# MLA latent RMS norm moved from the latents to the eviction of the up-projections, with the latent transposes and waits rescheduled

A Trainium2 kernel in raw Bass, reviewed for correctness before it was run.

## The reference

~~~python
import jax, jax.numpy as jnp
from jax import lax
import numpy as np
D_MODEL = 2048
BATCH = 1
SEQ = 256
DEPTH = 2
HEAD_DIM = 128
N_SB_HEADS = D_MODEL // (2 * HEAD_DIM)
N_FOX_HEADS = D_MODEL // (2 * HEAD_DIM)
SB_WIDTH = N_SB_HEADS * HEAD_DIM
FOX_WIDTH = N_FOX_HEADS * HEAD_DIM
IN_WIDTH = 3 * SB_WIDTH + 3 * FOX_WIDTH + N_FOX_HEADS
N_MLA_HEADS = 16
Q_LORA_RANK = 512
KV_LORA_RANK = 512
QK_NOPE_DIM = 128
QK_ROPE_DIM = 64
QK_HEAD_DIM = QK_NOPE_DIM + QK_ROPE_DIM
V_HEAD_DIM = 128
DOWN_WIDTH = Q_LORA_RANK + KV_LORA_RANK + QK_ROPE_DIM
D_FF = 4 * D_MODEL
BLOCK_Q = 128
ROPE_THETA = 10000.0
EPS = 1e-6
FORGET_BIAS_CENTER = 3.0
N_EVEN = (DEPTH + 1) // 2
N_ODD = DEPTH // 2
kernel_name = "hybrid_stickbreak_fox_mla_sqrelu"
def rmsnorm(x, g):
    x32 = x.astype(jnp.float32)
    y = x32 * lax.rsqrt(jnp.mean(x32 * x32, axis=-1, keepdims=True) + EPS)
    return (y * g.astype(jnp.float32)).astype(x.dtype)
def to_heads(t, n_heads):
    b, s, _ = t.shape
    return t.reshape(b, s, n_heads, -1).transpose(0, 2, 1, 3)
def query_blocks(q):
    b, h, s, d = q.shape
    return q.reshape(b, h, s // BLOCK_Q, BLOCK_Q, d).transpose(2, 0, 1, 3, 4)
def merge_blocks(o):
    nb, b, h, bq, d = o.shape
    return o.transpose(1, 0, 3, 2, 4).reshape(b, nb * bq, h * d)
def stick_breaking_attention(q, k, v):
    s = q.shape[2]
    scale = q.shape[-1] ** -0.5
    key_pos = jnp.arange(s)
    def one_block(args):
        qb, q0 = args
        z = jnp.einsum('bhqd,bhkd->bhqk', qb, k,
                       preferred_element_type=jnp.float32) * scale
        q_pos = q0 + jnp.arange(BLOCK_Q)
        strict = key_pos[None, :] < q_pos[:, None]
        log_beta = jax.nn.log_sigmoid(z)
        log_one_minus = jnp.where(strict, jax.nn.log_sigmoid(-z), 0.0)
        suffix = lax.cumsum(log_one_minus, axis=3, reverse=True) - log_one_minus
        w = jnp.where(strict, jnp.exp(log_beta + suffix), 0.0)
        return jnp.einsum('bhqk,bhkd->bhqd', w.astype(v.dtype), v,
                          preferred_element_type=jnp.float32).astype(v.dtype)
    starts = jnp.arange(s // BLOCK_Q, dtype=jnp.int32) * BLOCK_Q
    return merge_blocks(lax.map(one_block, (query_blocks(q), starts)))
def causal_softmax_attention(q, k, v, log_decay_cum=None):
    s = q.shape[2]
    scale = q.shape[-1] ** -0.5
    key_pos = jnp.arange(s)
    def one_block(args):
        qb, q0 = args
        logits = jnp.einsum('bhqd,bhkd->bhqk', qb, k,
                            preferred_element_type=jnp.float32) * scale
        if log_decay_cum is not None:
            f_q = lax.dynamic_slice_in_dim(log_decay_cum, q0, BLOCK_Q, axis=2)
            logits = logits + f_q[..., :, None] - log_decay_cum[..., None, :]
        q_pos = q0 + jnp.arange(BLOCK_Q)
        causal = key_pos[None, :] <= q_pos[:, None]
        p = jax.nn.softmax(jnp.where(causal, logits, -jnp.inf), axis=-1)
        return jnp.einsum('bhqk,bhkd->bhqd', p.astype(v.dtype), v,
                          preferred_element_type=jnp.float32).astype(v.dtype)
    starts = jnp.arange(s // BLOCK_Q, dtype=jnp.int32) * BLOCK_Q
    return merge_blocks(lax.map(one_block, (query_blocks(q), starts)))
def apply_rope(t, positions):
    half = t.shape[-1] // 2
    inv_freq = ROPE_THETA ** (-jnp.arange(half, dtype=jnp.float32) / half)
    ang = positions.astype(jnp.float32)[:, None, :, None] * inv_freq
    cos, sin = jnp.cos(ang), jnp.sin(ang)
    t32 = t.astype(jnp.float32)
    t1, t2 = t32[..., :half], t32[..., half:]
    return jnp.concatenate([t1 * cos - t2 * sin, t2 * cos + t1 * sin], axis=-1).astype(t.dtype)
def sb_fox_mixer(h, w_in, b_f, fox_q_g, fox_k_g, w_o):
    proj = h @ w_in
    cuts = np.cumsum([SB_WIDTH] * 3 + [FOX_WIDTH] * 3)
    q_sb, k_sb, v_sb, q_fx, k_fx, v_fx, f_logit = jnp.split(proj, cuts, axis=-1)
    o_sb = stick_breaking_attention(to_heads(q_sb, N_SB_HEADS),
                                    to_heads(k_sb, N_SB_HEADS),
                                    to_heads(v_sb, N_SB_HEADS))
    log_f = jax.nn.log_sigmoid(f_logit.astype(jnp.float32) + b_f.astype(jnp.float32))
    log_f_cum = jnp.cumsum(log_f, axis=1).transpose(0, 2, 1)
    q_f = rmsnorm(to_heads(q_fx, N_FOX_HEADS), fox_q_g)
    k_f = rmsnorm(to_heads(k_fx, N_FOX_HEADS), fox_k_g)
    o_fx = causal_softmax_attention(q_f, k_f, to_heads(v_fx, N_FOX_HEADS), log_f_cum)
    return jnp.concatenate([o_sb, o_fx], axis=-1) @ w_o
def mla_mixer(h, positions, w_down, q_a_g, kv_a_g, w_uq, w_ukv, q_g, k_g, w_o):
    b, s, _ = h.shape
    down = h @ w_down
    c_q, c_kv, k_pe = jnp.split(down, [Q_LORA_RANK, Q_LORA_RANK + KV_LORA_RANK], axis=-1)
    c_q = rmsnorm(c_q, q_a_g)
    c_kv = rmsnorm(c_kv, kv_a_g)
    q = to_heads(c_q @ w_uq, N_MLA_HEADS)
    kv = to_heads(c_kv @ w_ukv, N_MLA_HEADS)
    k_nope, v = kv[..., :QK_NOPE_DIM], kv[..., QK_NOPE_DIM:]
    k_pe = jnp.broadcast_to(k_pe[:, None], (b, N_MLA_HEADS, s, QK_ROPE_DIM))
    k = jnp.concatenate([k_nope, k_pe], axis=-1)
    q = rmsnorm(q, q_g)
    k = rmsnorm(k, k_g)
    q = jnp.concatenate([q[..., :QK_NOPE_DIM], apply_rope(q[..., QK_NOPE_DIM:], positions)], axis=-1)
    k = jnp.concatenate([k[..., :QK_NOPE_DIM], apply_rope(k[..., QK_NOPE_DIM:], positions)], axis=-1)
    o = causal_softmax_attention(q, k, v)
    return o @ w_o
def squared_relu_mlp(h, w_up, w_down):
    a = jnp.square(jax.nn.relu(h @ w_up))
    return a @ w_down
def setup_inputs(seed: int = 0) -> dict:
    key = jax.random.key(seed)
    ks = jax.random.split(key, 24)
    def dense(k, shape, fan_in):
        return jax.random.normal(k, shape, jnp.float32) * (fan_in ** -0.5)
    def gain(k, shape):
        return 1.0 + 0.02 * jax.random.normal(k, shape, jnp.float32)
    x = jax.random.normal(ks[0], (BATCH, SEQ, D_MODEL), jnp.float32)
    offsets = jax.random.randint(ks[1], (BATCH, 1), 0, 2048, dtype=jnp.int32)
    positions = offsets + jnp.arange(SEQ, dtype=jnp.int32)[None, :]
    return {
        "x": x,
        "positions": positions,
        "ln_mix_g": gain(ks[2], (DEPTH, D_MODEL)),
        "ln_mlp_g": gain(ks[3], (DEPTH, D_MODEL)),
        "sf_w_in": dense(ks[4], (N_EVEN, D_MODEL, IN_WIDTH), D_MODEL),
        "sf_b_f": FORGET_BIAS_CENTER + 0.1 * jax.random.normal(ks[5], (N_EVEN, N_FOX_HEADS), jnp.float32),
        "fox_q_g": gain(ks[6], (N_EVEN, HEAD_DIM)),
        "fox_k_g": gain(ks[7], (N_EVEN, HEAD_DIM)),
        "sf_w_o": dense(ks[8], (N_EVEN, SB_WIDTH + FOX_WIDTH, D_MODEL), SB_WIDTH + FOX_WIDTH),
        "mla_w_down": dense(ks[9], (N_ODD, D_MODEL, DOWN_WIDTH), D_MODEL),
        "mla_q_a_g": gain(ks[10], (N_ODD, Q_LORA_RANK)),
        "mla_kv_a_g": gain(ks[11], (N_ODD, KV_LORA_RANK)),
        "mla_w_uq": dense(ks[12], (N_ODD, Q_LORA_RANK, N_MLA_HEADS * QK_HEAD_DIM), Q_LORA_RANK),
        "mla_w_ukv": dense(ks[13], (N_ODD, KV_LORA_RANK, N_MLA_HEADS * (QK_NOPE_DIM + V_HEAD_DIM)), KV_LORA_RANK),
        "mla_q_g": gain(ks[14], (N_ODD, QK_HEAD_DIM)),
        "mla_k_g": gain(ks[15], (N_ODD, QK_HEAD_DIM)),
        "mla_w_o": dense(ks[16], (N_ODD, N_MLA_HEADS * V_HEAD_DIM, D_MODEL), N_MLA_HEADS * V_HEAD_DIM),
        "mlp_w_up": dense(ks[17], (DEPTH, D_MODEL, D_FF), D_MODEL),
        "mlp_w_down": dense(ks[18], (DEPTH, D_FF, D_MODEL), D_FF),
    }
def reference(x, positions, ln_mix_g, ln_mlp_g, sf_w_in, sf_b_f, fox_q_g, fox_k_g, sf_w_o,
              mla_w_down, mla_q_a_g, mla_kv_a_g, mla_w_uq, mla_w_ukv, mla_q_g, mla_k_g,
              mla_w_o, mlp_w_up, mlp_w_down):
    for layer in range(DEPTH):
        i = layer // 2
        h = rmsnorm(x, ln_mix_g[layer])
        if layer % 2 == 0:
            x = x + sb_fox_mixer(h, sf_w_in[i], sf_b_f[i], fox_q_g[i], fox_k_g[i], sf_w_o[i])
        else:
            x = x + mla_mixer(h, positions, mla_w_down[i], mla_q_a_g[i], mla_kv_a_g[i],
                              mla_w_uq[i], mla_w_ukv[i], mla_q_g[i], mla_k_g[i], mla_w_o[i])
        h = rmsnorm(x, ln_mlp_g[layer])
        x = x + squared_relu_mlp(h, mlp_w_up[layer], mlp_w_down[layer])
    return x
_drawn_inputs = setup_inputs
def setup_inputs(seed=0):
    import zlib
    import numpy as np
    out = dict(_drawn_inputs(seed))
    spreads = {}
    factors = {'ln_mix_g': 3.981,
     'sf_b_f': 40.848,
     'fox_q_g': 8.0,
     'fox_k_g': 8.0,
     'mla_q_a_g': 8.0,
     'mla_kv_a_g': 8.0,
     'mla_q_g': 8.0,
     'mla_k_g': 8.0}
    for name, (base, spread) in spreads.items():
        noise = np.random.default_rng([zlib.crc32(name.encode()), seed]).standard_normal(out[name].shape)
        drawn = base * np.exp(spread * noise) if base else spread * noise
        out[name] = __import__('jax').numpy.asarray(drawn.astype(out[name].dtype))
    for name, factor in factors.items():
        out[name] = (out[name] * factor).astype(out[name].dtype)
    return out
~~~

## The kernel before

This version passed the check below.

Parts that the change does not touch are left out, as marked.

~~~python
from contextlib import ExitStack
import math
import numpy as np
import concourse.bass as bass
from concourse import mybir
F32 = mybir.dt.float32
F32R = mybir.dt.float32r
I32 = mybir.dt.int32
ALU = mybir.AluOpType
ACT = mybir.ActivationFunctionType
AX_X = mybir.AxisListType.X
P = 128
T = 256
TT = T // P
D = 2048
KT = D // P
HD = 128
NHG = 8
D_FF = 8192
NB = D_FF // D
RANK = 512
NOPE, ROPE = 128, 64
HALF = ROPE // 2
QKD = NOPE + ROPE
EPS = 1e-6
THETA = 10000.0
NEG = -1e30
SB_SCALE = HD ** -0.5
MLA_SCALE = QKD ** -0.5
N = 512
AHEAD = 4
SLOTS = 4
COL_GROUPS = ((0, 1), (2, 3))
GROUPS = 4
CKV = (RANK + ROPE) // 2
# ... lines 36 to 59 left out
FAST_QUADS = 0, 1, 3, 4, 6, 7
PLAIN_QUADS = 2, 5
U_BUFFER = 0, 1, 2, 3, 0, 1
BLOCK_PIECES = 32 + 8 + 4 * len(FAST_QUADS) + 2 * len(PLAIN_QUADS) + 8
# ... lines 64 to 67 left out
P_END = P_MLP1 + NB * BLOCK_PIECES
# ... lines 69 to 113 left out
PIECES = all_pieces()
LAST_OF = {PIECES[n][1]: n for n in sorted(PIECES) if PIECES[n][0] in ("raw", "b22")}
# ... lines 116 to 122 left out
SHAPES = {**pieces_of(MIX0, P_MIX0), **pieces_of(MIX1, P_MIX1)}
# ... lines 124 to 134 left out
LATENT = {"ckva": (0, 0, CKV), "ckvb": (0, CKV, RANK - CKV), "cq": (1, 0, RANK)}
UP0, UP1 = 0, 4 * NB
ADDED_WO0, ADDED_MLP0, ADDED_WO1, ADDED_MLP1 = 0, 4, 4 + 4 * NB, 8 + 4 * NB
DOWN_BANK = (4, 6, 0, 2)
LAST_TURNS = tuple(quad_at(8) + j for j in (3, 5, 7))
LAST_TURN_BANK = 0, 4, 6
GAIN_COL = (0, 32, 16, 48)
FIRST = KT // 2
HALVED = 3
NORM_ADDED = (0, ADDED_WO0, ADDED_MLP0 + 4 * (NB - 1), ADDED_WO1)
# ... lines 145 to 150 left out
def plan_steps():
# ... lines 152 to 178 left out
    at(10, ("rows", "q0"))
    at(11, ("angles", 0))
    at(AT0["q2"] + 3, ("cum", 0))
    at(13, ("sines", 0))
    for o in (AT0["o0"], AT1["o0"]):
        for c in range(3):
            at(o + 8 * (c + 1) + 2, ("turn_x", c))
    at(AT1["ckva"] + 2, ("turn_x", 3))
    at(AT1["ckva"] + 5, ("norm_rows", 0))
    at(AT1["cq"] + 3, ("turn_c", 0))
    at(AT1["cq"] + 5, ("turn_c", 1))
    at(AT1["ukv0"], ("turn_c", 2), ("turn_c", 3))
    for g in range(8):
        b = [AT1[f"ukv{g + i}"] if g + i < 8 else AT1["o0"] for i in range(2)]
        k, q, ropes = (16 + 3 * g + i for i in range(3))
        if g < 7:
            at(b[1] + 1, ("turn", k))
            at(b[1] + 2, ("turn", q))
            at(b[1] + 3, ("turn", ropes))
    for g in range(6):
        b = [AT1[f"ukv{g + i}"] if g + i < 8 else AT1["o0"] + 4 * (g + i - 8) for i in range(4)]
        h = 16 + 2 * g
        at(b[2] + 1, ("scores", h))
# ... lines 202 to 204 left out
        at(b[3] + 1, ("out", h + 1))
    o = AT1["o0"]
    at(o, ("scores", 28), ("turn", 37))
    at(o + 1, ("turn", 38), ("scores", 29))
# ... lines 209 to 211 left out
    at(o + 5, ("probs", 31), ("out", 30), ("out", 31))
    for at_, chunks in ((AT0, MIX0), (AT1, MIX1)):
        for name, kind, loads in chunks:
            if name == "q0":
# ... lines 216 to 230 left out
STEPS = plan_steps()
def steps_after(n):
    return STEPS.get(n, [])
def build(nc, x, positions, ln_mix_g, ln_mlp_g, sf_w_in, sf_b_f, fox_q_g, fox_k_g, sf_w_o,
# ... lines 235 to 238 left out
    with ExitStack() as ctx:
        def sb(name, shape, dt=F32):
            return ctx.enter_context(nc.sbuf_tensor(name, shape, dt))
        def sem(name):
            return ctx.enter_context(nc.semaphore(name))
# ... lines 244 to 248 left out
        with nc.sbuf_tensor("sd_nat", [P, 4, 2, P], F32R) as sd_nat:
            pass
        nat = sb("nat", [P, 2, TT, N])
        with nc.sbuf_tensor("mix_r", [P, 8192], F32R) as mix_r:
            pass
        mix = sb("mix", [P, 8192])
        with nc.sbuf_tensor("heads_r", [P, 7, 3 * P], F32R) as heads_r:
            pass
        heads = sb("heads", [P, 7, 3 * P])
        with nc.sbuf_tensor("side_r", [P, 2, T], F32R) as side_r:
# ... lines 259 to 261 left out
        with nc.sbuf_tensor("sd_last", [P, 4, 2, P], F32R) as sd_last:
# ... lines 263 to 270 left out
        q_gain = sb("q_gain", [P, 2])
        rope_g = sb("rope_g", [P, 2, ROPE])
        b_f = sb("b_f", [P, NHG])
        fl = sb("fl", [P, 3, TT, NHG])
        log_f = sb("log_f", [P, TT, NHG])
        pos_i = sb("pos_i", [P, TT], I32)
        pos_f = sb("pos_f", [P, TT])
        inv_freq = sb("inv_freq", [P, HALF])
        rope_c = sb("rope_c", [P, 2, TT, ROPE])
        rope_s = sb("rope_s", [P, 2, TT, ROPE])
        kpe_ss = sb("kpe_ss", [P, TT])
        st = sb("st", [P, 4, 8])
        ss_x = sb("ss_x", [P, TT])
        ss_c = sb("ss_c", [P, TT, 4])
        r2_tok = sb("r2_tok", [P, TT])
        r_tok = sb("r_tok", [P, TT])
        mx = sb("mx", [P, 2, 2])
        nmx = sb("nmx", [P, 2, 2])
        row_sum = sb("row_sum", [P, 2, 2])
        row_inv = sb("row_inv", [P, 2, 2])
        qT = mix[:, 0:2048].rearrange("p (b h t) -> p b h t", b=2, h=4)
        kT = mix[:, 2048:4096].rearrange("p (b h t) -> p b h t", b=2, h=4)
        v_tok = mix[:, 4096:6144].rearrange("p (b s n) -> p b s n", b=2, s=TT)
        qT1 = mix[:, 0:1024].rearrange("p (b h t) -> p b h t", b=2, h=2)
        kT1 = mix[:, 1024:2048].rearrange("p (b h t) -> p b h t", b=2, h=2)
        rT1 = mix[:, 2048:2560].rearrange("p (b t) -> p b t", b=2)
        kv_tok = mix[:, 3072:6144].rearrange("p (b s h w n) -> p b s h w n", b=3, s=TT, h=2, w=2)
        q_tok = mix[:, 6144:6912].rearrange("p (s h n) -> p s h n", s=TT, h=2)
        k_tok = mix[:, 6912:7424].rearrange("p (s h n) -> p s h n", s=TT, h=2)
        q_rot = mix[:, 7424:7936].rearrange("p (w s h n) -> p w s h n", w=2, s=TT, h=2)
        k_rot = mix[:, 7936:8192].rearrange("p (s h n) -> p s h n", s=TT, h=2)
        o_buf = nat[:, 1, :, T:2 * T]
        sq_tok = nat[:, 0].rearrange("p s n -> p (s n)")[:, 0:4 * QKD].rearrange("p (m n) -> p m n", m=4)
        gain_in = nat[0:32, 0, 0, 0:P], nat[0:44, 0, 1, 0:P]
        sd = mix_r[:, 0:4096].rearrange("p (q i s t) -> p q i s t", q=4, i=4, s=2)
        cum_i, cum_j = mix_r[:, 7168:7424], mix[:, 7424:7680]
        log_f4 = mix[:, 7680:7936].rearrange("p (s b n) -> p s b n", s=TT, b=4)
        pick = mix[:, 7936:7944]
        kpe = side[:, 0].rearrange("p (s n) -> p s n", s=TT)
        kpe_r = side[:, 1].rearrange("p (s n) -> p s n", s=TT)
        kpe_t = side[:, 2].rearrange("p (s n) -> p s n", s=TT)
        ang = heads[:, 2, 0:2 * TT * HALF].rearrange("p (w s n) -> p w s n", w=2, s=TT)
        trig_n = heads[:, 3, 0:TT * HALF].rearrange("p (s n) -> p s n", s=TT)
        trig = heads[:, 4, 0:2 * TT * HALF].rearrange("p (w s n) -> p w s n", w=2, s=TT)
# ... lines 315 to 329 left out
        psum = ctx.enter_context(nc.psum_tensor("psum", [P, 8, N], F32))
        SCORES, PROBS, OUT, TURN = psum[:, 4], psum[:, 5], psum[:, 6], psum[:, 7]
# ... lines 332 to 343 left out
        r_ready = sem("r_ready")
        rows_read, cols_read = sem("rows_read"), sem("cols_read")
        right_read = sem("right_read")
        consts = sem("consts")
        const_step = sem("const_step")
        x_turned, h_hi = sem("x_turned"), sem("h_hi")
        gains_turned, gains_ready = sem("gains_turned"), sem("gains_ready")
        y_done, y_hi = sem("y_done"), sem("y_hi")
        split_done = sem("split_done")
        x_added = sem("x_added")
        sq_done = sem("sq_done")
        rows_stat, rows_ln = sem("rows_stat"), sem("rows_ln")
        squared = sem("squared")
        normed = sem("normed")
        trig_args, trig_done, rope_ready = sem("trig_args"), sem("trig_done"), sem("rope_ready")
        logf_in, logf_abs, logf_ln, logf_ready = sem("logf_in"), sem("logf_abs"), sem("logf_ln"), sem("logf_ready")
        turned, turn_read = sem("turned"), sem("turn_read")
        c_turned, c_hi, c_ready = sem("c_turned"), sem("c_hi"), sem("c_ready")
        q_scaled, q_roped = sem("q_scaled"), sem("q_roped")
        pool_step = sem("pool_step")
        scores_done, scores_read = sem("scores_done"), sem("scores_read")
        cum_done, cum_hi, cum_ready, decay_ready = sem("cum_done"), sem("cum_hi"), sem("cum_ready"), sem("decay_ready")
        max_ready = sem("max_ready")
        exp_done = sem("exp_done")
# ... lines 368 to 380 left out
        def raw_piece(n):
# ... lines 382 to 389 left out
            return raw[:, load % SLOTS, half * size:(half + 1) * size]
        def half_piece(n, which):
            kts, width = shape_of(n)
            return halves[:, n % SLOTS, which, 0:N if PIECES[n][0] == "b22" else flat(kts, width)]
# ... lines 394 to 477 left out
        def _(pool):
# ... lines 479 to 503 left out
            for n in range(NHG):
                if n >= 2:
                    pool.wait_ge(scores_done, NHG + n - 1)
                pool.tensor_scalar(side_r[:, n % 2], cum_j, pick[:, n:n + 1], None, ALU.mult).then_inc(decay_ready, 1)
            def u_blocks(layer, b0, m):
                q = FAST_QUADS[m]
# ... lines 510 to 551 left out
            for g in range(8):
                pool.wait_ge(rows_read, ROWS1[f"uq{g}"] + 1)
                for tt in range(TT):
                    q = q_tok[:, tt, :, NOPE:QKD]
# ... lines 556 to 578 left out
        def _(act):
# ... lines 580 to 597 left out
            powers = [0]
            def power(m):
                powers[0] += 1
                act.wait_ge(rows_stat, powers[0])
# ... lines 602 to 642 left out
            split_hi(2)
            def evict(dst, src, scale=None):
                if scale is None:
                    return nc.scalar.copy(dst, src)
                return nc.scalar.activation(dst, src, ACT.Copy, scale=scale)
            def square_rows(pairs):
                for src, junk, total, scale in pairs:
                    ins = nc.scalar.activation(junk, src, ACT.Square, accum_out=total,
                                               **({} if scale is None else {"scale": scale}))
                ins.then_inc(squared, 1)
            def rows(name, last_piece, no):
                wide_rows(name, last_piece, no).then_inc(rows_read, 1)
                if name == "v1b":
                    act.wait_ge(logf_in, 1)
                    own(nc.scalar.activation(fl[:, 2], fl[:, 1], ACT.Abs))
                    own(nc.scalar.activation(fl[:, 0], fl[:, 2], ACT.Exp, scale=-1.0))
                    nc.scalar.activation(fl[:, 2], fl[:, 0], ACT.Ln, bias=1.0).then_inc(logf_ln, 1)
                if name in ("q2", "k2", "q3", "k3"):
                    power(8)
                elif name in ("ckvb", "cq"):
                    power(TT)
                elif name[:2] == "uq" and name != "uq7":
                    power(8)
            def late_squares(no):
                act.wait_ge(rows_read, no + 1)
                square_rows([(q_tok[:, tt, e], sq_tok[:, 2 * tt + e], st[:, 0, 2 * tt + e:1 + 2 * tt + e], None)
                             for tt in range(TT) for e in range(2)])
                power(8)
            def wide_rows(name, last_piece, no):
                act.wait_ge(pieces_used, last_piece + 1)
                act.wait_ge(r_ready, 1 + (no >= len(ROWS0)))
                banks = [psum[:, rows_bank(no) + tt] for tt in range(TT)]
                if name in LATENT:
                    cols = LATENT[name][2]
                    part = TT if name == "ckvb" else 0
                    square_rows([(banks[tt][:, 0:cols], mix[:, 7168 + tt * N:7168 + tt * N + cols],
                                  st[:, 0, part + tt:part + tt + 1], r_tok[:, tt:tt + 1]) for tt in range(TT)])
                elif name[:3] == "ukv":
                    square_rows([(banks[tt][:, 2 * e * HD:2 * e * HD + NOPE], nat[:, 1, tt, e * NOPE:(e + 1) * NOPE],
                                  st[:, 0, 4 + 2 * tt + e:5 + 2 * tt + e], None) for tt in range(TT) for e in range(2)])
                elif name[:2] == "uq":
                    if int(name[2]):
                        act.wait_ge(turned, 16 + 3 * int(name[2]))
                    if name != "uq7":
                        square_rows([(banks[tt][:, e * QKD:(e + 1) * QKD], sq_tok[:, 2 * tt + e],
                                      st[:, 0, 2 * tt + e:1 + 2 * tt + e], None) for tt in range(TT) for e in range(2)])
                elif name in ("q2", "k2", "q3", "k3"):
                    square_rows([(banks[tt][:, e * HD:(e + 1) * HD], mix[:, 6144 + (4 * tt + e) * HD:6144 + (4 * tt + e + 1) * HD],
                                  st[:, 0, 4 * tt + e:4 * tt + e + 1], r_tok[:, tt:tt + 1]) for tt in range(TT) for e in range(4)])
                for tt in range(TT):
                    r = r_tok[:, tt:tt + 1]
                    if name[0] in "qk":
                        ins = evict(nat[:, "qk".index(name[0]), tt], banks[tt], r)
                    elif name in ("v1a", "v1b"):
                        half = name == "v1b"
                        ins = evict(v_tok[:, 1, tt, half * N // 2:(half + 1) * N // 2], banks[tt][:, 0:N // 2], r)
                        if half:
                            ins = evict(fl[:, 0, tt], banks[tt][:, N // 2:N // 2 + NHG], r)
                    elif name[0] == "v":
                        ins = evict(v_tok[:, int(name[1]) % 2, tt], banks[tt], r)
                    elif name in LATENT:
                        which, col, cols = LATENT[name]
                        ins = evict(nat[:, which, tt, col:col + cols], banks[tt][:, 0:cols], r)
                        if name == "ckvb":
                            ins = evict(kpe[:, tt], banks[tt][:, cols:cols + ROPE], r)
                    elif name[:3] == "ukv":
                        ins = evict(kv_tok[:, int(name[3]) % 3, tt].rearrange("p h w n -> p (h w n)"), banks[tt])
                    else:
                        ins = evict(q_tok[:, tt].rearrange("p h n -> p (h n)"), banks[tt][:, 0:2 * QKD])
                return ins
            def cum():
                act.wait_ge(cum_done, 1)
                nc.scalar.copy(cum_i, TURN[:, 0:T]).then_inc(cum_hi, 1)
            def turn(t):
                if t < 16:
                    act.wait_ge(turned, t + 1)
                    g, what, half = t // 4, (t % 4) // 2, t % 2
                    dst = (qT, kT)[what][:, g % 2, 2 * half:2 * half + 2]
                    scale = ((SB_SCALE, None), (q_gain[:, 0:1], gains[:, 65:66]))[g // 2][what]
                    evict(dst, TURN.rearrange("p (h t) -> p h t", h=2), scale).then_inc(turn_read, 1)
            def turn_c(n):
                act.wait_ge(c_turned, n + 1)
                for i in range(2):
# ... lines 726 to 762 left out
            def mixer(chunks, start, rows_no, norm):
                n = start
                for name, kind, loads in chunks:
                    for j in range(2 * len(loads)):
                        for what, arg in steps_after(n):
                            if what == "split":
                                split_hi(n + AHEAD)
                            elif what == "split_first":
                                split_hi(arg)
                            elif what == "turn_x":
                                if arg == 3:
                                    turned_x(norm - 1, 3, DOWN_BANK[3])
                                else:
                                    turned_x(norm, arg, out_bank(arg))
                            elif what == "rows":
                                rows(arg, n, rows_no[arg])
                            elif what == "squares":
                                late_squares(rows_no[arg])
                            elif what == "first_r":
                                power(TT)
                            elif what == "square_x":
                                square_x(arg)
                            elif what == "first_x":
                                first_x(arg)
                            elif what == "sines":
                                act.wait_ge(trig_args, 1)
                                nc.scalar.activation(trig, ang, ACT.Sin).then_inc(trig_done, 1)
                                act.preload_act_table_set("natural_log_exp_and_others")
# ... lines 791 to 794 left out
                            elif what == "norm_rows":
                                power(TT)
                            else:
                                {"turn": turn, "turn_c": turn_c, "scores": scores, "probs": probs,
                                 "out": head_out}[what](arg)
                        n += 1
            def token_sums_hi(no, i):
# ... lines 802 to 837 left out
        def _(dve):
# ... lines 839 to 848 left out
            stats = [0]
            def power(m, inv_count):
                v.tensor_scalar(st[:, 1, 0:m], st[:, 0, 0:m], inv_count, EPS, ALU.mult, ALU.add).then_inc(rows_stat, 1)
                stats[0] += 1
# ... lines 853 to 894 left out
            def other_gains():
                dve.wait_ge(gains_turned, 2)
                own(v.tensor_copy(gains[:, 32:76], psum[:, 7, 0:44]))
                v.tensor_scalar(q_gain[:, 0:1], gains[:, 64:65], SB_SCALE, None, ALU.mult)
                v.tensor_scalar(q_gain[:, 1:2], gains[:, 74:75], MLA_SCALE, None, ALU.mult).then_inc(gains_ready, 1)
            def first_x(s):
                dve.wait_ge(first_hi, s + 1)
# ... lines 902 to 923 left out
            def first_r():
                dve.wait_ge(act_step, 2)
                own(v.tensor_copy(st[:, 0, 0:TT], ss_x[:]))
                power(TT, 1.0 / D)
                v.tensor_tensor(r_tok[:], st[:, 3, 0:TT], st[:, 2, 0:TT], ALU.mult).then_inc(r_ready, 1)
            def cum():
                rows_of = [slice(32 * b, 32 * b + 32) for b in range(4)]
# ... lines 931 to 933 left out
                v.tensor_tensor(cum_i[rows_of[1]], TURN[rows_of[1], 0:T], cum_i[rows_of[1]].bitcast(F32), ALU.subtract)
                v.tensor_scalar(cum_j[rows_of[2]], cum_i[rows_of[2]].bitcast(F32), -1.0, None, ALU.mult)
                own(v.tensor_tensor(cum_j[rows_of[3]], cum_i[rows_of[3]].bitcast(F32), TURN[rows_of[3], 0:T], ALU.subtract))
                v.tensor_scalar(cum_i[64:P], cum_j[64:P], 0.0, 1.0, ALU.mult, ALU.add).then_inc(cum_ready, 1)
            normed_no = [0]
            def rows(name, no):
                if name == "v1b":
                    dve.wait_ge(rows_read, no + 1)
                    bias = b_f[:].unsqueeze(1).broadcast_to([P, TT, NHG])
                    v.tensor_tensor(fl[:, 1], fl[:, 0], bias, ALU.add).then_inc(logf_in, 1)
                    dve.wait_ge(logf_in, 1)
# ... lines 945 to 948 left out
                    dve.wait_ge(logf_ready, 1)
                    v.tensor_copy(log_f4[:, :, :, 0:NHG], log_f[:].unsqueeze(2).broadcast_to([P, TT, 4, NHG]))\
                     .then_inc(logf_ready, 1)
                elif name in ("q2", "k2", "q3", "k3"):
                    w = nat[:, "qk".index(name[0])].rearrange("p s (h n) -> p (s h) n", n=HD)
                    dve.wait_ge(squared, 1 + ("q2", "k2", "q3", "k3").index(name))
                    power(8, 1.0 / HD)
                    dve.wait_ge(rows_read, no + 1)
                    own(v.tensor_tensor(st[:, 3], st[:, 3], st[:, 2], ALU.mult))
                    v.tensor_tensor(w, w, st[:, 3].unsqueeze(2).broadcast_to([P, 8, HD]), ALU.mult)\
                     .then_inc(normed, 1)
                    normed_no[0] += 1
                    dve.wait_ge(normed, normed_no[0])
                elif name in ("ckvb", "cq"):
                    w = nat[:, ("ckvb", "cq").index(name)]
                    dve.wait_ge(squared, 6 + (name == "cq"))
                    if name == "ckvb":
                        own(v.tensor_tensor(st[:, 0, 0:TT], st[:, 0, 0:TT], st[:, 0, TT:2 * TT], ALU.add))
                    power(TT, 1.0 / RANK)
                    own(v.tensor_tensor(st[:, 3, 0:TT], st[:, 3, 0:TT], st[:, 2, 0:TT], ALU.mult))
                    dve.wait_ge(rows_read, no + 1)
                    v.tensor_tensor(w, w, st[:, 3, 0:TT].unsqueeze(2).broadcast_to([P, TT, N]), ALU.mult)\
                     .then_inc(normed, 1)
                    normed_no[0] += 1
                    dve.wait_ge(normed, normed_no[0])
                    if name == "ckvb":
                        own(v.tensor_tensor(kpe_t, kpe, kpe, ALU.mult))
                        own(v.tensor_reduce(kpe_ss[:], kpe_t, AX_X, ALU.add))
                        v.tensor_tensor(kpe_r, kpe, rope_c[:, 1], ALU.mult)
                        v.tensor_tensor(kpe_t[:, :, 0:HALF], kpe[:, :, HALF:ROPE], rope_s[:, 1, :, 0:HALF], ALU.mult)
                        own(v.tensor_tensor(kpe_t[:, :, HALF:ROPE], kpe[:, :, 0:HALF], rope_s[:, 1, :, HALF:ROPE], ALU.mult))
                        own(v.tensor_tensor(kpe_r, kpe_r, kpe_t, ALU.add))
                elif name[:2] == "uq":
                    g = int(name[2])
                    q = q_tok.rearrange("p s h n -> p (s h) n")
                    dve.wait_ge(squared, 7 + 2 * g + 2)
                    own(v.tensor_tensor(st[:, 0, 4:8].rearrange("p (s h) -> p s h", s=TT),
                                        st[:, 0, 4:8].rearrange("p (s h) -> p s h", s=TT),
                                        kpe_ss[:].unsqueeze(2).broadcast_to([P, TT, 2]), ALU.add))
                    power(8, 1.0 / QKD)
                    v.tensor_tensor(st[:, 3], st[:, 3], st[:, 2], ALU.mult).then_inc(rk_ready, 1)
                    dve.wait_ge(rk_ready, g + 1)
                    dve.wait_ge(rows_read, no + 1)
                    rk = st[:, 3, 4:8].rearrange("p (s h) -> p s h", s=TT).unsqueeze(3)
                    v.tensor_tensor(k_tok, kv_tok[:, g % 3, :, :, 0], rk.broadcast_to([P, TT, 2, NOPE]), ALU.mult)\
                     .then_inc(k_scaled, 1)
                    q = q[:, :, 0:NOPE]
                    v.tensor_tensor(q, q, st[:, 3, 0:4].unsqueeze(2).broadcast_to([P, 4, NOPE]), ALU.mult)\
                     .then_inc(q_scaled, 1)
            def norm_rows():
                dve.wait_ge(sq_done, 8)
                own(v.tensor_reduce(st[:, 0, 0:TT], ss_c[:], AX_X, ALU.add))
                power(TT, 1.0 / D)
                v.tensor_tensor(r_tok[:], st[:, 3, 0:TT], st[:, 2, 0:TT], ALU.mult).then_inc(r_ready, 1)
            def turn(t):
                dve.wait_ge(turned, t + 1)
                g, what = (t - 16) // 3, (t - 16) % 3
                src = TURN.rearrange("p (h t) -> p h t", h=2)
                if what == 2:
                    v.tensor_copy(rT1[:, g % 2], src[:, 0])
                    for e in range(2):
                        own_rows = slice(e * ROPE, (e + 1) * ROPE)
                        ins = v.tensor_copy(kr_pad[own_rows, g % 2, e], src[own_rows, 1])
                else:
                    ins = v.tensor_scalar((kT1, qT1)[what][:, g % 2], src, (gains[:, 75:76], q_gain[:, 1:2])[what], None,
                                          ALU.mult)
                ins.then_inc(turn_read, 1)
            def turn_c(n):
                dve.wait_ge(c_hi, n + 1)
                for i in range(2):
# ... lines 1019 to 1021 left out
                    ins = v.scalar_tensor_tensor(out=tile[:, 1], in0=psum[:, 7 - n % 2, i * T:(i + 1) * T],
                                                 scalar=gains[:, col:col + 1], in1=tile[:, 0].bitcast(F32),
                                                 op0=ALU.mult, op1=ALU.subtract)
                ins.then_inc(c_ready, 1)
            def scores(n, piece):
                b = n % 2
# ... lines 1028 to 1036 left out
                else:
# ... lines 1038 to 1042 left out
                    dve.wait_ge(scores_read, n + 1)
                    v.tensor_scalar(nmx[:, b], mx[:, b], -1.0, None, ALU.mult).then_inc(max_ready, 1)
                    split_lo(piece)
                    dve.wait_ge(exp_done, n + 1)
# ... lines 1047 to 1062 left out
            def mixer(chunks, start, rows_no, norm):
                n = start
                for name, kind, loads in chunks:
                    for j in range(2 * len(loads)):
# ... lines 1067 to 1077 left out
                        for what, arg in steps:
# ... lines 1079 to 1081 left out
                            elif what == "split_first":
                                split_lo(arg)
                            elif what == "scores":
                                scores(arg, n + AHEAD)
                            elif what == "rows":
                                rows(arg, rows_no[arg])
                            elif what == "turn_x":
                                if arg == 3:
                                    h_split(norm - 1, 3, DOWN_BANK[3])
                                else:
                                    h_split(norm, arg, out_bank(arg))
                            elif what == "first_x":
                                first_x(arg)
                            elif what == "gains":
                                other_gains()
                            elif what == "angles":
                                angles()
                            elif what == "sines":
                                rope_tables()
                            elif what == "first_r":
                                first_r()
                            elif what == "cum":
                                cum()
                            elif what == "norm_rows":
                                norm_rows()
                            elif what == "turn":
                                if arg >= 16:
                                    turn(arg)
                            elif what not in ("square_x", "squares"):
                                {"turn_c": turn_c, "probs": probs, "out": head_out}[what](arg)
                        n += 1
            def inverse_square(layer):
                dve.wait_ge(sq_done, 4 + 8 * layer)
                own(v.tensor_reduce(st[:, 0, 0:TT], ss_c[:], AX_X, ALU.add))
                own(v.tensor_scalar(st[:, 1, 0:TT], st[:, 0, 0:TT], 1.0 / D, EPS, ALU.mult, ALU.add))
                own(v.reciprocal(r2_tok[:], st[:, 1, 0:TT]))
# ... lines 1118 to 1251 left out
        def _(pe):
# ... lines 1253 to 1351 left out
            def turn(t):
                if t < 16:
# ... lines 1354 to 1356 left out
                    if g < 2:
                        pe.wait_ge(rows_read, 3 * g + what + 1)
                    else:
                        pe.wait_ge(normed, 2 * (g - 2) + what + 1)
                    srcs = [nat[:, what, tt, (2 * half + e) * HD:(2 * half + e + 1) * HD] for e in range(2) for tt in range(TT)]
                else:
                    g, what = (t - 16) // 3, (t - 16) % 3
# ... lines 1364 to 1366 left out
                    else:
                        w = (k_tok, q_tok)[what]
                        srcs = [w[:, tt, e, 0:NOPE] for e in range(2) for tt in range(TT)]
                if t:
                    pe.wait_ge(turn_read, t)
                for i, s in enumerate(srcs):
                    ins = nc.tensor.transpose(TURN[:, i * P:(i + 1) * P], s, ident[:])
                ins.then_inc(turned, 1)
            def turn_c(n):
                pe.wait_ge(normed, 5 + n // 2)
                if n >= 2:
                    pe.wait_ge(c_ready, n - 1)
                w = nat[:, n // 2]
                for i in range(2):
                    for tt in range(TT):
                        k = 2 * (n % 2) + i
                        ins = nc.tensor.transpose(psum[:, 7 - n % 2, i * T + tt * P:i * T + (tt + 1) * P],
                                                  w[:, tt, k * P:(k + 1) * P], ident[:])
                ins.then_inc(c_turned, 1)
# ... lines 1386 to 1431 left out
            def head_out(n):
# ... lines 1433 to 1443 left out
                if n < 16:
                    g, e = n // 4, n % 4
                    pe.wait_ge(rows_read, ROWS0["v1b" if g == 1 else f"v{g}"] + 1)
                    vs = [v_tok[:, g % 2, tt, e * HD:(e + 1) * HD] for tt in range(TT)]
                else:
# ... lines 1449 to 1452 left out
            def mixer(chunks, start, rows_no, splits0, heads0, norm):
                n = start
                for name, kind, loads in chunks:
                    count = 2 * len(loads)
                    latent = name[:2] in ("uk", "uq")
                    total = 4 if latent else KT
                    if kind != "cols":
                        no = rows_no[name]
                        if no >= 2:
                            pe.wait_ge(rows_read, no - 1)
                        if name == "ckva":
                            pe.wait_ge(split_done, splits0 + 1)
                    else:
                        c = int(name[1])
                        if c < 2:
                            pe.wait_ge(rows_read, (len(ROWS0) if heads0 == 0 else len(ROWS0) + len(ROWS1)) - 1 + c)
                        else:
                            pe.wait_ge(split_done, splits0 + 4 + c - 1)
                    for j in range(count):
# ... lines 1472 to 1475 left out
                            n += 1
                            continue
                        pe.wait_ge(lo_done, n + 1)
                        if kind == "cols":
                            if c == 0:
                                pe.wait_ge(out_ready, heads0 + 2 * j + 2)
                            last = piece_rows(n, j * kts, total, out_bank(c), lambda k, s: a[:, k, s])
                        elif latent:
                            src = 0 if name[:3] == "ukv" else 4
                            pe.wait_ge(c_ready, 2 if src == 0 else 4)
                            last = piece_rows(n, j * kts, total, rows_bank(no), lambda k, s, src=src: latent_tile(src + k)[:, s])
                        else:
                            if norm == 1:
                                pe.wait_ge(first_split, min(FIRST, kts * (j + 1) // 2))
                            else:
                                pe.wait_ge(split_done, splits0 + min(4, (kts * (j + 1) + 3) // 4))
                            last = piece_rows(n, j * kts, total, rows_bank(no), lambda k, s: h[:, k, s])
                        last.then_inc(pieces_used, 1)
                        for what, arg in steps_after(n):
                            if what == "turn_x":
                                if arg == 3:
                                    pe.wait_ge(x_added, NORM_ADDED[norm - 1] + 4)
                                    turn_x(3, DOWN_BANK[3])
                                else:
                                    pe.wait_ge(x_added, NORM_ADDED[norm] + arg + 1)
                                    turn_x(arg, out_bank(arg))
                            elif what == "first_x":
                                first_x(arg)
                            elif what == "gains":
                                other_gains()
                            elif what == "cum":
                                cum()
                            elif what in ("turn", "turn_c", "scores", "probs", "out"):
                                {"turn": turn, "turn_c": turn_c, "scores": scores, "probs": probs,
                                 "out": head_out}[what](arg)
                        n += 1
            def product(bank, x_hi, x_lo, n, half, start, stop):
# ... lines 1513 to 1541 left out
            def mlp_block(layer, b0):
# ... lines 1543 to 1561 left out
                for c in (0, 3):
                    if c == 0:
                        pe.wait_ge(cols_read, up0 + 3)
                    else:
                        pe.wait_ge(cols_read, up0 + 4)
                        for q in range(8):
                            if q in FAST_QUADS:
                                pe.wait_ge(sd_ready, 6 * no + FAST_QUADS.index(q) + 1)
                                fast_quad(base + quad_at(q), q, added0 + 1)
                            else:
# ... lines 1572 to 1597 left out
_INS = ["x", "positions", "ln_mix_g", "ln_mlp_g", "sf_w_in", "sf_b_f", "fox_q_g", "fox_k_g", "sf_w_o",
        "mla_w_down", "mla_q_a_g", "mla_kv_a_g", "mla_w_uq", "mla_w_ukv", "mla_q_g", "mla_k_g",
        "mla_w_o", "mlp_w_up", "mlp_w_down"]
def kernel(**inputs):
# ... lines 1602 to 1607 left out
    for name in _INS:
        arr = _np.ascontiguousarray(inputs[name])
        arrays[f"in_{name}"] = arr
        args.append(nc.dram_tensor(f"in_{name}", arr.shape, _mybir.dt.from_np(arr.dtype), kind="ExternalInput").ap())
    out = nc.dram_tensor("out_x", (1, T, D), F32, kind="ExternalOutput").ap()
# ... lines 1613 to 1616 left out
~~~

## The change

The latents c_kv and c_q are no longer normalised in place before they are transposed. They are transposed as evicted, and the per-token inverse RMS is computed beside that into `s_c`. It is applied as the ACT scale when the `ukv` and `uq` products leave PSUM, which is valid because a per-token factor commutes with the matmul. This takes the square, power and DVE multiply chain off the path to the transposes, so `turn_c` can run earlier and the first latent pieces can start as soon as their own two tiles are ready.

~~~diff
--- before.py
+++ after.py
@@ -184,11 +184,13 @@
         for c in range(3):
             at(o + 8 * (c + 1) + 2, ("turn_x", c))
     at(AT1["ckva"] + 2, ("turn_x", 3))
     at(AT1["ckva"] + 5, ("norm_rows", 0))
-    at(AT1["cq"] + 3, ("turn_c", 0))
-    at(AT1["cq"] + 5, ("turn_c", 1))
+    at(AT1["cq"] + 1, ("turn_c", 0))
+    at(AT1["cq"] + 2, ("turn_c", 1))
+    at(AT1["cq"] + 4, ("latent_scale", 0))
     at(AT1["ukv0"], ("turn_c", 2), ("turn_c", 3))
+    at(AT1["uq0"], ("latent_scale", 1))
     for g in range(8):
         b = [AT1[f"ukv{g + i}"] if g + i < 8 else AT1["o0"] for i in range(2)]
         k, q, ropes = (16 + 3 * g + i for i in range(3))
         if g < 7:
@@ -281,8 +283,9 @@
         kpe_ss = sb("kpe_ss", [P, TT])
         st = sb("st", [P, 4, 8])
         ss_x = sb("ss_x", [P, TT])
         ss_c = sb("ss_c", [P, TT, 4])
+        s_c = sb("s_c", [P, 2, TT])
         r2_tok = sb("r2_tok", [P, TT])
         r_tok = sb("r_tok", [P, TT])
         mx = sb("mx", [P, 2, 2])
         nmx = sb("nmx", [P, 2, 2])
@@ -354,8 +357,9 @@
         sq_done = sem("sq_done")
         rows_stat, rows_ln = sem("rows_stat"), sem("rows_ln")
         squared = sem("squared")
         normed = sem("normed")
+        scale_ready = sem("scale_ready")
         trig_args, trig_done, rope_ready = sem("trig_args"), sem("trig_done"), sem("rope_ready")
         logf_in, logf_abs, logf_ln, logf_ready = sem("logf_in"), sem("logf_abs"), sem("logf_ln"), sem("logf_ready")
         turned, turn_read = sem("turned"), sem("turn_read")
         c_turned, c_hi, c_ready = sem("c_turned"), sem("c_hi"), sem("c_ready")
@@ -658,12 +662,15 @@
                     own(nc.scalar.activation(fl[:, 0], fl[:, 2], ACT.Exp, scale=-1.0))
                     nc.scalar.activation(fl[:, 2], fl[:, 0], ACT.Ln, bias=1.0).then_inc(logf_ln, 1)
                 if name in ("q2", "k2", "q3", "k3"):
                     power(8)
-                elif name in ("ckvb", "cq"):
-                    power(TT)
                 elif name[:2] == "uq" and name != "uq7":
                     power(8)
+            def latent_scale(which):
+                act.wait_ge(rows_read, ROWS1[("ckvb", "cq")[which]] + 1)
+                square_rows([(nat[:, which, tt], mix[:, 7168 + tt * N:7168 + (tt + 1) * N], st[:, 0, tt:tt + 1], None)
+                             for tt in range(TT)])
+                power(TT)
             def late_squares(no):
                 act.wait_ge(rows_read, no + 1)
                 square_rows([(q_tok[:, tt, e], sq_tok[:, 2 * tt + e], st[:, 0, 2 * tt + e:1 + 2 * tt + e], None)
                              for tt in range(TT) for e in range(2)])
@@ -671,22 +678,24 @@
             def wide_rows(name, last_piece, no):
                 act.wait_ge(pieces_used, last_piece + 1)
                 act.wait_ge(r_ready, 1 + (no >= len(ROWS0)))
                 banks = [psum[:, rows_bank(no) + tt] for tt in range(TT)]
-                if name in LATENT:
-                    cols = LATENT[name][2]
-                    part = TT if name == "ckvb" else 0
-                    square_rows([(banks[tt][:, 0:cols], mix[:, 7168 + tt * N:7168 + tt * N + cols],
-                                  st[:, 0, part + tt:part + tt + 1], r_tok[:, tt:tt + 1]) for tt in range(TT)])
-                elif name[:3] == "ukv":
-                    square_rows([(banks[tt][:, 2 * e * HD:2 * e * HD + NOPE], nat[:, 1, tt, e * NOPE:(e + 1) * NOPE],
-                                  st[:, 0, 4 + 2 * tt + e:5 + 2 * tt + e], None) for tt in range(TT) for e in range(2)])
+                if name[:3] == "ukv":
+                    if name == "ukv0":
+                        act.wait_ge(scale_ready, 1)
+                    junk = mix[:, 7168:8192].rearrange("p (s n) -> p s n", s=TT) if name == "ukv0" else nat[:, 1]
+                    square_rows([(banks[tt][:, 2 * e * HD:2 * e * HD + NOPE], junk[:, tt, e * NOPE:(e + 1) * NOPE],
+                                  st[:, 0, 4 + 2 * tt + e:5 + 2 * tt + e], s_c[:, 0, tt:tt + 1])
+                                 for tt in range(TT) for e in range(2)])
                 elif name[:2] == "uq":
-                    if int(name[2]):
+                    if name == "uq0":
+                        act.wait_ge(scale_ready, 2)
+                    else:
                         act.wait_ge(turned, 16 + 3 * int(name[2]))
                     if name != "uq7":
                         square_rows([(banks[tt][:, e * QKD:(e + 1) * QKD], sq_tok[:, 2 * tt + e],
-                                      st[:, 0, 2 * tt + e:1 + 2 * tt + e], None) for tt in range(TT) for e in range(2)])
+                                      st[:, 0, 2 * tt + e:1 + 2 * tt + e], s_c[:, 1, tt:tt + 1])
+                                     for tt in range(TT) for e in range(2)])
                 elif name in ("q2", "k2", "q3", "k3"):
                     square_rows([(banks[tt][:, e * HD:(e + 1) * HD], mix[:, 6144 + (4 * tt + e) * HD:6144 + (4 * tt + e + 1) * HD],
                                   st[:, 0, 4 * tt + e:4 * tt + e + 1], r_tok[:, tt:tt + 1]) for tt in range(TT) for e in range(4)])
                 for tt in range(TT):
@@ -705,11 +714,13 @@
                         ins = evict(nat[:, which, tt, col:col + cols], banks[tt][:, 0:cols], r)
                         if name == "ckvb":
                             ins = evict(kpe[:, tt], banks[tt][:, cols:cols + ROPE], r)
                     elif name[:3] == "ukv":
-                        ins = evict(kv_tok[:, int(name[3]) % 3, tt].rearrange("p h w n -> p (h w n)"), banks[tt])
+                        ins = evict(kv_tok[:, int(name[3]) % 3, tt].rearrange("p h w n -> p (h w n)"), banks[tt],
+                                    s_c[:, 0, tt:tt + 1])
                     else:
-                        ins = evict(q_tok[:, tt].rearrange("p h n -> p (h n)"), banks[tt][:, 0:2 * QKD])
+                        ins = evict(q_tok[:, tt].rearrange("p h n -> p (h n)"), banks[tt][:, 0:2 * QKD],
+                                    s_c[:, 1, tt:tt + 1])
                 return ins
             def cum():
                 act.wait_ge(cum_done, 1)
                 nc.scalar.copy(cum_i, TURN[:, 0:T]).then_inc(cum_hi, 1)
@@ -777,8 +788,10 @@
                             elif what == "rows":
                                 rows(arg, n, rows_no[arg])
                             elif what == "squares":
                                 late_squares(rows_no[arg])
+                            elif what == "latent_scale":
+                                latent_scale(arg)
                             elif what == "first_r":
                                 power(TT)
                             elif what == "square_x":
                                 square_x(arg)
@@ -958,31 +971,12 @@
                     v.tensor_tensor(w, w, st[:, 3].unsqueeze(2).broadcast_to([P, 8, HD]), ALU.mult)\
                      .then_inc(normed, 1)
                     normed_no[0] += 1
                     dve.wait_ge(normed, normed_no[0])
-                elif name in ("ckvb", "cq"):
-                    w = nat[:, ("ckvb", "cq").index(name)]
-                    dve.wait_ge(squared, 6 + (name == "cq"))
-                    if name == "ckvb":
-                        own(v.tensor_tensor(st[:, 0, 0:TT], st[:, 0, 0:TT], st[:, 0, TT:2 * TT], ALU.add))
-                    power(TT, 1.0 / RANK)
-                    own(v.tensor_tensor(st[:, 3, 0:TT], st[:, 3, 0:TT], st[:, 2, 0:TT], ALU.mult))
-                    dve.wait_ge(rows_read, no + 1)
-                    v.tensor_tensor(w, w, st[:, 3, 0:TT].unsqueeze(2).broadcast_to([P, TT, N]), ALU.mult)\
-                     .then_inc(normed, 1)
-                    normed_no[0] += 1
-                    dve.wait_ge(normed, normed_no[0])
-                    if name == "ckvb":
-                        own(v.tensor_tensor(kpe_t, kpe, kpe, ALU.mult))
-                        own(v.tensor_reduce(kpe_ss[:], kpe_t, AX_X, ALU.add))
-                        v.tensor_tensor(kpe_r, kpe, rope_c[:, 1], ALU.mult)
-                        v.tensor_tensor(kpe_t[:, :, 0:HALF], kpe[:, :, HALF:ROPE], rope_s[:, 1, :, 0:HALF], ALU.mult)
-                        own(v.tensor_tensor(kpe_t[:, :, HALF:ROPE], kpe[:, :, 0:HALF], rope_s[:, 1, :, HALF:ROPE], ALU.mult))
-                        own(v.tensor_tensor(kpe_r, kpe_r, kpe_t, ALU.add))
                 elif name[:2] == "uq":
                     g = int(name[2])
                     q = q_tok.rearrange("p s h n -> p (s h) n")
-                    dve.wait_ge(squared, 7 + 2 * g + 2)
+                    dve.wait_ge(squared, 8 + 2 * g)
                     own(v.tensor_tensor(st[:, 0, 4:8].rearrange("p (s h) -> p s h", s=TT),
                                         st[:, 0, 4:8].rearrange("p (s h) -> p s h", s=TT),
                                         kpe_ss[:].unsqueeze(2).broadcast_to([P, TT, 2]), ALU.add))
                     power(8, 1.0 / QKD)
@@ -994,8 +988,19 @@
                      .then_inc(k_scaled, 1)
                     q = q[:, :, 0:NOPE]
                     v.tensor_tensor(q, q, st[:, 3, 0:4].unsqueeze(2).broadcast_to([P, 4, NOPE]), ALU.mult)\
                      .then_inc(q_scaled, 1)
+            def latent_scale(which):
+                dve.wait_ge(squared, 5 + 2 * which)
+                power(TT, 1.0 / RANK)
+                v.tensor_tensor(s_c[:, which], st[:, 3, 0:TT], st[:, 2, 0:TT], ALU.mult).then_inc(scale_ready, 1)
+                if which == 0:
+                    own(v.tensor_tensor(kpe_t, kpe, kpe, ALU.mult))
+                    own(v.tensor_reduce(kpe_ss[:], kpe_t, AX_X, ALU.add))
+                    v.tensor_tensor(kpe_r, kpe, rope_c[:, 1], ALU.mult)
+                    v.tensor_tensor(kpe_t[:, :, 0:HALF], kpe[:, :, HALF:ROPE], rope_s[:, 1, :, 0:HALF], ALU.mult)
+                    own(v.tensor_tensor(kpe_t[:, :, HALF:ROPE], kpe[:, :, 0:HALF], rope_s[:, 1, :, HALF:ROPE], ALU.mult))
+                    own(v.tensor_tensor(kpe_r, kpe_r, kpe_t, ALU.add))
             def norm_rows():
                 dve.wait_ge(sq_done, 8)
                 own(v.tensor_reduce(st[:, 0, 0:TT], ss_c[:], AX_X, ALU.add))
                 power(TT, 1.0 / D)
@@ -1103,8 +1108,10 @@
                             elif what == "cum":
                                 cum()
                             elif what == "norm_rows":
                                 norm_rows()
+                            elif what == "latent_scale":
+                                latent_scale(arg)
                             elif what == "turn":
                                 if arg >= 16:
                                     turn(arg)
                             elif what not in ("square_x", "squares"):
@@ -1372,9 +1379,9 @@
                 for i, s in enumerate(srcs):
                     ins = nc.tensor.transpose(TURN[:, i * P:(i + 1) * P], s, ident[:])
                 ins.then_inc(turned, 1)
             def turn_c(n):
-                pe.wait_ge(normed, 5 + n // 2)
+                pe.wait_ge(rows_read, ROWS1[("ckvb", "cq")[n // 2]] + 1)
                 if n >= 2:
                     pe.wait_ge(c_ready, n - 1)
                 w = nat[:, n // 2]
                 for i in range(2):
@@ -1481,9 +1488,9 @@
                                 pe.wait_ge(out_ready, heads0 + 2 * j + 2)
                             last = piece_rows(n, j * kts, total, out_bank(c), lambda k, s: a[:, k, s])
                         elif latent:
                             src = 0 if name[:3] == "ukv" else 4
-                            pe.wait_ge(c_ready, 2 if src == 0 else 4)
+                            pe.wait_ge(c_ready, src // 2 + j + 1)
                             last = piece_rows(n, j * kts, total, rows_bank(no), lambda k, s, src=src: latent_tile(src + k)[:, s])
                         else:
                             if norm == 1:
                                 pe.wait_ge(first_split, min(FIRST, kts * (j + 1) // 2))
~~~

## The check

The check is the build for the chip, then a run in the instruction-level simulator with its race detector on. The run must end, and the outputs must be finite and agree with the reference within bounds. The ways it can end:

A. it passes
B. a data race: two accesses to the same memory (SBUF, PSUM or DRAM) that nothing orders, a PSUM bank conflict among them
C. a semaphore race: a wait that different increments can meet, or an increment or clear that is not ordered with a wait and can change what the wait sees
D. deadlock or hang: instructions wait on each other for ever, whether the build finds the cycle, the simulator stops, or the run times out
E. NaN or inf turns up in an output or on the way
F. wrong values: finite, but they differ from the reference by more than the check allows
G. a read of memory that was never written or still holds another tile's data, or an access out of bounds
H. the build refuses the kernel: no space, an operand or instruction that the hardware rules do not allow, or a check of the builder such as low-precision accumulation
I. the chip stops the program with an error

## The review, before the run

**Algebra.** The gain is applied per partition after the transpose. The token factor is applied by `evict(..., s_c[:, 0, tt:tt + 1])` for `ukv`, which covers k_nope and v, and by `s_c[:, 1, ...]` for `uq`. The squares that feed the q and k norms carry the same scale. `kpe` is still evicted with `r` alone, as the reference requires. `latent_scale` squares all 512 columns of `nat[:, which, tt]`, already scaled by `r`, and divides by RANK. The hi/lo split is relative, so unnormalised latents lose nothing.

**Count of `squared`.** Layer 0 gives 4. Then come latent_scale(0) = 5, ukv0 = 6, latent_scale(1) = 7, uq0 = 8, ukv1 = 9 and uq1 = 10. The late squares of uq7 give 22. The waits `5 + 2 * which` and `8 + 2 * g` match (8 + 14 = 22). This needs rows(ukv0) before step `AT1["uq0"]`. The old plan needed rows(cq) before the `turn_c(2)` step at `ukv0`, so rows run no later than a chunk's last piece.

**Count of `power`.** Both engines call it in the order norm_rows, latent_scale(0), latent_scale(1), uq0, with sizes TT, TT, TT, 8. `normed` now stops at 4, and its remaining visible PE wait asks for at most 4.

**`c_ready`.** `turn_c(n)` covers tiles 2n and 2n+1. A piece holds two k-tiles, so `src // 2 + j + 1` gives 1, 2 for `ukv` and 3, 4 for `uq`.

**Deadlock.** PE at cq+1 waits for `rows_read` of ckvb, which ACT does at the end of ckvb. That is before any `split_hi` that needs PE to pass cq+1. rows(ukv0) waits for `scale_ready` 1, produced at cq+4. rows(uq0) waits for 2, produced one step earlier. ACT and DVE meet in `latent_scale` at the same step, as they already do in `norm_rows`.

**`st`.** latent_scale(1) overwrites `st[:, 0, 0:2]` after ukv0 has waited for `scale_ready` 1. uq0 overwrites `st[:, 0, 0:4]` after `scale_ready` 2. The ukv0 sums in columns 4:8 are untouched by the power(TT) in between.

**`nat`.** nat[:, 1] must survive until latent_scale(1), so the ukv0 junk moved to `mix[:, 7168:8192]`. ukv1 writes nat[:, 1] only after ACT passed `scale_ready` 2 and PE's transposes, through `pieces_used`. `sq_tok` overwrites nat[:, 0] in rows(uq0), long after turn_c(0) and turn_c(1).

**PSUM.** Banks 7 and 6 alternate, and turn_c(2) and turn_c(3) wait for `c_ready` 1 and 2. The earlier turn_x contents were split before the last ckva pieces could run, through the `split_done` waits. The first layer-1 use of TURN comes at ukv1+1.

**`kpe`.** DVE reads it after `squared` 5. ACT issues that increment only after it has waited for the ckvb eviction. `kpe_ss` and `kpe_r` are finished before rows(uq0) signals `rk_ready`.

**Later users of mix 7168:8192.** `k_tok`, `q_rot` and `k_rot` are first written after `rows_read` of uq0, which follows all three junk writers on ACT.

**Least trust.** The ukv0 junk (7168:7424 and 7680:7936) and the latent_scale(1) junk overlap. Between them ACT waits only for `rows_read` of cq, which does not cover ukv0, and, in `split_hi`, for `raw_loaded` and `pieces_used`, which do not cover it either. Only ACT's program order separates the two writes. Nobody reads these bytes, and the Trainium skill's page on ScalarE's and PSUM's queues calls ACT strict FIFO. The hazard that its VectorE page measures is a read after write, not a second write. A detector that ignores program order within an engine would still report this pair. The overlap of the `latent_scale(0)` and ukv0 junk is ordered by a wait (`scale_ready` 1), so that reading cannot be dismissed.

**Smaller doubts.** The hidden `latent_tile` could share storage with `h`. With tile k on h[k], cq pieces 0 and 1 have consumed h[0..3] by cq+1, so the earlier turn_c would still be safe. `s_c` adds 16 bytes per partition.

Chances: A 0.68, B 0.18, C 0.01, D 0.05, E 0.01, F 0.03, G 0.01, H 0.02, I 0.01.

Forecast: A

## The result

The version failed with a data race.

~~~text
RaceCondition: Single-core race (core 0)
WRITE(mix) without proper synchronization with prior op WRITE(mix) which is Activation instruction #787, but this WRITE is only synchronized with Activation instructions through #783.
Prior Instruction I-3110 : ACT Activation wait:S[scale_ready]>=1 out=[dt.float32@mix_set+7168:[[8192, 128], [1, 128]], dt.float32@st_set+4:[[32, 128], [1, 1]]] in=[dt.float32@psum_set+1024:[[4096, 128], [1, 128]], 0, dt.float32@s_c_set:[[4, 128], [1, 1]], 0] func=ActivationFunctionType.Square 
Current Instruction I-3120 : ACT Activation wait:S[rows_read]>=16 out=[dt.float32@mix_set+7168:[[8192, 128], [1, 512]], dt.float32@st_set:[[32, 128], [1, 1]]] in=[dt.float32@nat_set+1024:[[2048, 128], [1, 512]], 0, 1, 0] func=ActivationFunctionType.Square 
~~~

## The repair

A later version passed the same check. Against the failing version:

~~~diff
--- before.py
+++ after.py
@@ -660,19 +660,19 @@
                     act.wait_ge(logf_in, 1)
                     own(nc.scalar.activation(fl[:, 2], fl[:, 1], ACT.Abs))
                     own(nc.scalar.activation(fl[:, 0], fl[:, 2], ACT.Exp, scale=-1.0))
                     nc.scalar.activation(fl[:, 2], fl[:, 0], ACT.Ln, bias=1.0).then_inc(logf_ln, 1)
                 if name in ("q2", "k2", "q3", "k3"):
                     power(8)
                 elif name[:2] == "uq" and name != "uq7":
                     power(8)
             def latent_scale(which):
-                act.wait_ge(rows_read, ROWS1[("ckvb", "cq")[which]] + 1)
+                act.wait_ge(rows_read, ROWS1[("ckvb", "ukv0")[which]] + 1)
                 square_rows([(nat[:, which, tt], mix[:, 7168 + tt * N:7168 + (tt + 1) * N], st[:, 0, tt:tt + 1], None)
                              for tt in range(TT)])
                 power(TT)
             def late_squares(no):
                 act.wait_ge(rows_read, no + 1)
                 square_rows([(q_tok[:, tt, e], sq_tok[:, 2 * tt + e], st[:, 0, 2 * tt + e:1 + 2 * tt + e], None)
                              for tt in range(TT) for e in range(2)])
                 power(8)
             def wide_rows(name, last_piece, no):
~~~

## Why

The two racing writes are both ACT squares whose element-wise output is thrown away. The new `wide_rows` moves the `ukv0` junk to `mix[:, 7168:8192]`, written by `junk[:, tt, e * NOPE:(e + 1) * NOPE]`. With NOPE = 128 and rows of 512, the four squares cover 7168:7296, 7296:7424, 7680:7808 and 7808:7936. The new `latent_scale` writes `mix[:, 7168 + tt * N:7168 + (tt + 1) * N]`, that is 7168:7680 and 7680:8192, so it covers all four.

The tool names exactly this pair. The prior write starts at `mix_set+7168`, is 128 wide, sends its sum to `st_set+4` and waits on `scale_ready` 1. That is `ukv0` with tt = 0, e = 0. The current write starts at `mix_set+7168`, is 512 wide, sends its sum to `st_set` and waits `S[rows_read]>=16`. It reads `nat_set+1024`, so it is `latent_scale(1)` with tt = 0.

The wait of 16 is `ROWS1["cq"] + 1`. That count is reached at the last `cq` eviction, and the tool says ACT is known complete only through #783. The `ukv0` square is #787, after it. By the tool's account, no wait ahead of the second write raises that mark to #787.

Counting `squared` shows the gap as well. `latent_scale(0)` raises it to 5, `ukv0` to 6, `latent_scale(1)` to 7. DVE waits for 5 and 7 and then for `8 + 2 * g`. No printed wait asks for 6 before ACT starts the squares that make 7. The `power(TT)` that would make ACT wait on DVE comes after those squares inside `latent_scale`.

The neighbouring reuse is ordered. The `ukv0` squares also overwrite the junk of `latent_scale(0)`, but they wait for `scale_ready` 1, and DVE raises that only after `squared` 5.

The repair changes one word in the wait, from `("ckvb", "cq")[which]` to `("ckvb", "ukv0")[which]`. For which = 1, ACT now waits for the `rows_read` increment of `ukv0` (17 if `ukv0` directly follows `cq` in `ROWS1`). That increment sits on the last `ukv0` eviction, which `wide_rows` issues after all four squares. The wait therefore puts both `latent_scale(1)` writes behind all four earlier ones. It still implies the `cq` eviction, because ACT raises `rows_read` in order, so the read of `nat[:, 1]` stays covered. The wait is on an earlier ACT instruction, and the run with it passed, so it closes no cycle.

This is a real ordering edge that holds independently of the checker. For which = 0 nothing changes. The algebra, `s_c`, the new `c_ready` count, the earlier `turn_c` steps and the dropped DVE multiply have nothing to do with the fault. The passing version keeps all of them.

Giving the `latent_scale(1)` junk an area disjoint from the `ukv0` junk would remove the overlap too; not run. The evidence does not settle what the extra wait costs in time. The detector's whole rule is not printed either, only that program order on ACT was not enough for this pair.

## On a chip

Nothing shown points to harm on a chip: both writes are discarded squares in `mix`, no visible line reads those bytes before `k_tok`, `q_rot` and `k_rot` overwrite them, and the sums go to different `st` columns. This rests on the code, and on the Trainium skill's page "PSUM — Partial Sum Buffer", which calls the ScalarE queue strict FIFO. No chip run is shown, so as far as the evidence goes only the checker objects.

## The review in hindsight

The review found the fault and chose another letter. It gave the overlapping ranges, and wrote "Between them ACT waits only for `rows_read` of cq, which does not cover ukv0. Only ACT's program order separates the two writes." The tool reports the same pair of writes and the same wait.

The step that went wrong is the next one: "Nobody reads these bytes", with strict FIFO and the remark that the measured hazard "is a read after write, not a second write". This answers whether the values are harmed on a chip. The check asks whether two accesses are ordered by a synchronisation the detector can see. The lack of a measured write-after-write hazard was weighed towards a pass, without a line of code to show that the check counts such a pair as ordered.

The code gave a warning before any run. The kernel orders some instructions of one engine by semaphores, as in `.then_inc(logf_in, 1)` followed by `dve.wait_ge(logf_in, 1)` on DVE itself, so queue order was not being relied on there. The review's own count, ukv0 = 6 between 5 and 7, also shows that none of the waits it lists asks for 6. Its sentence "that reading cannot be dismissed" left the suspicion open, yet the forecast was A at 0.68.

The closing of the other places (counts, `c_ready`, `st`, `nat`, deadlock) agrees with the repaired run, which kept all of them.

## What to carry to other kernels

When a change moves an ACT scratch or junk output into a region that another instruction also uses as scratch, list every pair of overlapping writes and find the wait or explicit drain that covers the earlier one, even when both run on ACT and nobody reads the bytes. In this run's race detector, program order on ACT did not order two writes. Check the count the wait names: here a wait for an earlier eviction did not reach the write it had to cover, and waiting for the following eviction fixed it.
